# A change to a kernel

A Trainium2 kernel in Tile. Each change is traced through the code before it is run; then its result is given, and at the end why.

## The inputs

From the reference program:

~~~python
D_MODEL = 1024
BATCH = 1
SEQ = 512
DEPTH = 2
CHUNK = 64
N_META = 16
Q_BLOCK = 128
N_A = max(1, DEPTH // 2)
N_B = DEPTH - N_A
N_HEADS = 8
A_HEAD_DIM = D_MODEL // N_HEADS
A_KV_HEADS = 2
IDX_HEADS = 8
IDX_DIM = 64
TOPK_MAX = 256
A_Q = N_HEADS * A_HEAD_DIM
A_KV = A_KV_HEADS * A_HEAD_DIM
A_IDXQ = IDX_HEADS * IDX_DIM
A_SPLITS = [A_Q, A_Q + A_KV, A_Q + 2 * A_KV, A_Q + 2 * A_KV + A_IDXQ,
            A_Q + 2 * A_KV + A_IDXQ + IDX_DIM]
A_IN = A_Q + 2 * A_KV + A_IDXQ + IDX_DIM + IDX_HEADS
B_HEAD_DIM = D_MODEL // (2 * N_HEADS)
B_V_DIM = 2 * B_HEAD_DIM
B_Q = 2 * N_HEADS * B_HEAD_DIM
B_KV = 2 * N_HEADS * B_HEAD_DIM + N_HEADS * B_V_DIM
REL_BUCKETS = 32
REL_MAX_DIST = 128
D_FF = 2816
CONV_W = 3
EPS = 1e-6
NEG_INF = -1e30
FAR_CHUNK = 1 << 30
kernel_name = "yoco_dsa_diffattn_convffn_trunk"
_drawn_inputs = setup_inputs
def setup_inputs(seed: int = 0) -> dict:
    key = jax.random.key(seed)
    ks = jax.random.split(key, 26)
    f32 = jnp.float32
    def nrm(k, shape, scale):
        return jax.random.normal(k, shape, f32) * scale
    def gain(k, shape):
        return 1.0 + 0.05 * jax.random.normal(k, shape, f32)
    return {
        "x": nrm(ks[0], (BATCH, SEQ, D_MODEL), 1.0),
        "meta_tokens": nrm(ks[1], (N_META, D_MODEL), 1.0),
        "rel_table": nrm(ks[2], (REL_BUCKETS, N_HEADS), 0.5),
        "ln_attn_g": gain(ks[3], (DEPTH, D_MODEL)),
        "ln_ffn_g": gain(ks[4], (DEPTH, D_MODEL)),
        "w_in_a": nrm(ks[5], (N_A, D_MODEL, A_IN), D_MODEL ** -0.5),
        "w_o_a": nrm(ks[6], (N_A, A_Q, D_MODEL), A_Q ** -0.5),
        "qn_a": gain(ks[7], (N_A, A_HEAD_DIM)),
        "kn_a": gain(ks[8], (N_A, A_HEAD_DIM)),
        "kv_norm_g": gain(ks[9], (D_MODEL,)),
        "w_kv_b": nrm(ks[10], (D_MODEL, B_KV), D_MODEL ** -0.5),
        "kn_b": gain(ks[11], (B_HEAD_DIM,)),
        "w_q_b": nrm(ks[12], (N_B, D_MODEL, B_Q), D_MODEL ** -0.5),
        "qn_b": gain(ks[13], (N_B, B_HEAD_DIM)),
        "lam_q1": nrm(ks[14], (N_B, B_HEAD_DIM), 0.1),
        "lam_k1": nrm(ks[15], (N_B, B_HEAD_DIM), 0.1),
        "lam_q2": nrm(ks[16], (N_B, B_HEAD_DIM), 0.1),
        "lam_k2": nrm(ks[17], (N_B, B_HEAD_DIM), 0.1),
        "subln_b": gain(ks[18], (N_B, B_V_DIM)),
        "w_o_b": nrm(ks[19], (N_B, N_HEADS * B_V_DIM, D_MODEL), (N_HEADS * B_V_DIM) ** -0.5),
        "w_up": nrm(ks[20], (DEPTH, D_MODEL, 2 * D_FF), D_MODEL ** -0.5),
        "conv_w": nrm(ks[21], (DEPTH, CONV_W, 2 * D_FF), CONV_W ** -0.5),
        "conv_b": nrm(ks[22], (DEPTH, 2 * D_FF), 0.01),
        "w_down": nrm(ks[23], (DEPTH, D_FF, D_MODEL), D_FF ** -0.5),
    }
def setup_inputs(seed=0):
    import zlib
    import numpy as np
    out = dict(_drawn_inputs(seed))
    spreads = {}
    factors = {'qn_a': 4.619,
     'kn_a': 4.793,
     'lam_q1': 200.0,
     'conv_b': 4.514,
     'kn_b': 3.111,
     'qn_b': 3.179,
     'subln_b': 2.944}
    for name, (base, spread) in spreads.items():
        noise = np.random.default_rng([zlib.crc32(name.encode()), seed]).standard_normal(out[name].shape)
        drawn = base * np.exp(spread * noise) if base else spread * noise
        out[name] = __import__('jax').numpy.asarray(drawn.astype(out[name].dtype))
    for name, factor in factors.items():
        out[name] = (out[name] * factor).astype(out[name].dtype)
    return out
~~~

## The kernel

This version passes the check below. Parts that the changes do not touch are left out, as marked.

~~~python
import heapq
import math
import concourse.bass as bass
import concourse.tile as tile
from concourse import mybir
from concourse._compat import with_exitstack
from concourse.masks import make_identity
F32 = mybir.dt.float32
F32R = mybir.dt.float32r
AF = mybir.ActivationFunctionType
OP = mybir.AluOpType
PSUM = bass.MemoryType.PSUM
# ... lines 13 to 15 left out
T = 528
NM = 16
NB = 4
HN = (272, 256)
# ... lines 20 to 27 left out
C_G = 0
# ... lines 29 to 45 left out
    def tile(self, shape, dt, tag, name, bufs=None):
        return self.p.tile(shape, dt, tag=tag, name=name, bufs=self.b[tag])
class Weights:
    RAW = 3
    RING = {"w": 3, "s": 2}
    def __init__(self, nc, pool, par):
        self.nc, self.pool, self.par = nc, pool, par
        self.units, self.loads, self.raw, self.out = [], [], {}, {}
        self.loaded = self.scaled = self.ready = self.taken = self.freed = 0
        self.held = {"w": 0, "s": 0}
        self.sums, self.summed = {}, 0
        self.extra = None
    def add(self, src, n=8, m=128, g=None, lo="v", fold=None):
        self.units.append(("c", (len(self.loads),), n, m, lo))
        self.loads.append((src, n, m, g, fold))
    def add_pair(self, a, b):
        r = (len(self.loads), len(self.loads) + 1)
        for kind in ("G", "S12", "S34", "A22"):
            self.units.append((kind, r, 8, 128, "p" if kind == "A22" else "v"))
        for src in (a, b):
            self.loads.append((src, 8, 128, None, None))
    def load(self):
        src, n, m, g, fold = self.loads[self.loaded]
        raw = self.pool.tile([128, 8, 128], F32, tag="raw", name="raw", bufs=self.RAW)
        dst = raw[:, :n, :m]
        self.nc.sync.dma_start(dst if fold is None else dst.rearrange("p (a k) c -> p a k c", a=fold), src)
        self.raw[self.loaded] = raw
        self.loaded += 1
    def scale(self):
        src, n, m, g, fold = self.loads[self.scaled]
        if g is not None:
# ... lines 77 to 81 left out
    def add_up(self):
        kind, rs = self.units[self.summed][:2]
        if self.ring(kind) == "s":
            g, v = (self.raw[r] for r in rs)
            t = self.extra.tile([128, 8, 128], F32, tag="S", name="S", bufs=2)
            add = self.nc.gpsimd.tensor_tensor
            if kind == "S12":
                add(t[:, 0:4], v[:, 0:4], v[:, 4:8], op=OP.add)
                add(t[:, 4:8], t[:, 0:4], g[:, 0:4], op=OP.subtract)
                self.s2 = t[:, 4:8]
            else:
                add(t[:, 0:4], g[:, 0:4], v[:, 0:4], op=OP.subtract)
                add(t[:, 4:8], g[:, 4:8], self.s2, op=OP.subtract)
            self.sums[self.summed] = t
        self.summed += 1
    def can_add_up(self):
# ... lines 98 to 100 left out
        if self.ring(kind) == "s":
            return self.extra is not None and rs[-1] < self.scaled and len(self.sums) < 2
        return True
    def split(self):
        nc = self.nc
        kind, rs, n, m, lo = self.units[self.ready]
        ring = self.ring(kind)
        pool, tag = (self.pool, "") if ring == "w" else (self.extra, "s")
        if ring == "s":
            r = self.sums.pop(self.ready)
# ... lines 111 to 115 left out
        hi = pool.tile([128, 8, 128], F32R, tag=tag + "hi", name="hi", bufs=self.RING[ring])
        lt = pool.tile([128, 8, 128], F32R, tag=tag + "lo", name="lo", bufs=self.RING[ring])
        nc.scalar.copy(hi[:, :n, :m], r)
        eng = nc.vector if lo == "v" else nc.gpsimd
        eng.tensor_tensor(lt[:, :n, :m], r, hi[:, :n, :m].bitcast(F32), op=OP.subtract)
# ... lines 121 to 123 left out
        self.out[self.ready] = (hi, lt)
        self.held[ring] += 1
        self.ready += 1
    def can_split(self):
# ... lines 128 to 131 left out
        if ring == "s" and self.extra is None:
# ... lines 133 to 160 left out
class Trunk:
# ... lines 162 to 167 left out
    def pool(self, name, bufs=1, space=None):
        kw = {} if space is None else {"space": space}
        return self.tc.tile_pool(name=name, bufs=bufs, **kw)
    def pe(self, us):
        self.clock += us
        if self.bg is not None:
# ... lines 174 to 177 left out
    def poll(self):
        while self.later and self.later[0][0] <= self.clock:
            heapq.heappop(self.later)[2]()
        while self.bg is not None and self.credit > 0:
# ... lines 182 to 190 left out
    def fill(self, us):
        end = self.clock + us
        while self.filler is not None and self.clock < end:
            try:
                if next(self.filler) is False:
# ... lines 196 to 201 left out
    def drain(self):
        while self.filler is not None:
            c = self.clock
            self.fill(1e6)
            assert self.filler is None or self.clock > c, "filler is blocked"
    def run(self, gen):
        for _ in gen:
            self.poll()
    def mm(self, out, w, x, k, s, kw=0, kx=0, m=128, start=0, first=False, last=False):
        c0 = start if s == 0 else 0
# ... lines 212 to 215 left out
        for p, (wi, xi) in enumerate(((0, 0), (0, 1), (1, 0))):
# ... lines 217 to 219 left out
    def lin(self, x, evac, n=8, m=128, start=0, halves=(0, 1), w=None, kw=0, kx=0, done=True, tag="sp"):
        if w is None:
# ... lines 222 to 230 left out
    def halves(self, name):
        return tuple(self.ps.tile([128, 512], F32, tag="one", name=name) for _ in range(2))
# ... lines 233 to 237 left out
    def setup(self):
# ... lines 239 to 255 left out
        for s in (1, 0):
            c = slice(HO[s], HO[s] + HN[s])
# ... lines 258 to 283 left out
    def plan_weights(self):
        a, add = self.a, self.wt.add
        add(a["w_in"][16][:, :, 0:72], m=72)
        for j in range(4):
            add(a["w_in"][12 + j], lo="v" if j < 2 else "p")
        for j in range(8, 12):
            add(a["w_in"][j], lo="p")
        for j in range(8):
            add(a["w_in"][j], lo="p")
        wo = a["w_o_a"].rearrange("(a m) p k c -> a p m k c", m=2)
        for g in range(2):
            for j in range(4):
                add(wo[j][:, :, 4 * g:4 * g + 4, :], lo="p" if g == 0 else "v", fold=2)
        self.plan_ffn(0)
        for p in range(4):
            for src, j, g in self.project_order(p):
                add(a[src][j], g=C_G + 8 * g)
        for m in range(KC):
            add(a["w_o_b"][m][:, 0:6, :], n=6)
        wo = a["w_o_b"].rearrange("(a m) p k c -> a p m k c", m=4)
        for j in range(2):
            add(wo[j][:, :, 6:8, :], fold=4)
        self.plan_ffn(1)
    def project_order(self, p):
        return [("w_kv", p, 2), ("w_kv", 4 + p, 2), ("w_q", p, 3), ("w_q", 4 + p, 3),
                ("w_kv", 8 + 2 * p, 2), ("w_kv", 9 + 2 * p, 2)]
    PARTS = ((0, 6), (6, 12), (12, 17), (17, 22))
    PLAIN = 2
    def plan_ffn(self, l):
        wu, wd = self.a["w_up"][l], self.a["w_down"][l]
        for f in range(NF):
            if f < self.PLAIN:
                for e in range(2):
                    self.wt.add(wu[f + NF * e])
            else:
                self.wt.add_pair(wu[f], wu[f + NF])
            for f0, f1 in self.PARTS:
                if f == (f1 if f1 < NF else NF - 1):
                    for m in range(KC):
                        self.wt.add(wd[m][:, f0:f1, :], n=f1 - f0)
    def table(self, func, after=None):
        src = self.warm[:, 0:1] if after is None else after
        self.nc.scalar.activation(self.warm[:src.shape[0], 1:2], src, func, scale=0.0)
    def lam(self, tmp):
        nc, par = self.nc, self.par
        lam = tmp.tile([128, 4], F32, name="lam")
        junk = tmp.tile([128, 64], F32, name="junk")
        for s in range(2):
            c = C_LAM + 128 * s
            nc.vector.tensor_tensor_reduce(out=junk, in0=par[:, c:c + 64], in1=par[:, c + 64:c + 128],
                                           scale=1.0, scalar=0.0, op0=OP.mult, op1=OP.add,
                                           accum_out=lam[:, s:s + 1])
        nc.scalar.activation(lam[:, 0:2], lam[:, 0:2], AF.Exp)
        nc.vector.tensor_sub(lam[:, 2:3], lam[:, 1:2], lam[:, 0:1])
        nc.vector.tensor_scalar(self.nlam, lam[:, 2:3], 1.0, -LAM_INIT, op0=OP.mult, op1=OP.add)
    HALF_REL = ((0, 512), (512, NREL))
    def bias_table(self, ps, tmp):
        nc = self.nc
        b = ps.tile([128, 1024], F32, tag="sp", name="btab")
        for (c0, c1), oh in zip(self.HALF_REL, self.oh):
            row = tmp.tile([8, T], F32, tag="q", name="brow", bufs=16)
            n = c1 - c0
            nc.tensor.matmul(b[:8, c0:c0 + n], self.tab, oh[:, :n], start=True, stop=True)
            nc.vector.tensor_scalar(row[:, :n], b[:8, c0:c0 + n], -1.0, None, op0=OP.mult)
            nc.gpsimd.dma_start(self.nbias[:, :, c0:c1], row[:, None, :n].to_broadcast([8, 128, n]))
        self.pe(2.2)
        big = tmp.tile([64, 64], F32, name="big")
        nc.gpsimd.memset(big, BIG)
        nc.gpsimd.dma_start(
            bass.AP(tensor=self.nbias.tensor, offset=self.nbias.offset + 127 + 464,
                    ap=[[NREL - 1, 64], [128 * NREL, 8], [1, 64]]), big[:, None, :].to_broadcast([64, 8, 64]))
        nc.gpsimd.dma_start(
            self.mbias, bass.AP(tensor=self.nbias.tensor, offset=self.nbias.offset + 127 + 400,
                                ap=[[NREL - 1, 16], [128 * NREL, 8], [1, 16]]))
    def bias(self, pool, i, h, bufs):
        if i < 0:
            return self.mbias[:, h, :]
        k = n_keys(i)
        t = pool.tile([128, T], F32, tag="nb", name="nb", bufs=bufs)
        self.nc.sync.dma_start(
            t[:, :k], bass.AP(tensor=self.nbias.tensor,
                              offset=self.nbias.offset + h * 128 * NREL + 127 + 528 - k,
                              ap=[[NREL - 1, 128], [1, k]]))
        return t[:, :k]
    def xtile(self, s):
        n = HN[s] + 8 * s
        full = tuple(self.X.tile([128, 8, n], F32R, tag=f"x{w}{s}", name=f"x{w}{s}") for w in "hl")
        return tuple(t[:, :, 8 * s:] for t in full) + full
    def add_h(self, m, ps, s, start=0, whole=False):
        c0 = start if s == 0 else HO[1]
        c1 = T if s == 1 or whole else HN[0]
        self.nc.vector.tensor_tensor(self.h[m][:, c0:c1], ps[:, 240 + c0:240 + c1], self.h[m][:, c0:c1], op=OP.add)
    def norm_sum(self, tmp, s, m, start=0):
        nc = self.nc
        c0, n = (start, HN[s] - start) if s == 0 else (HO[s], HN[s])
        acc = self.acc[s][:, :n]
        if m == 0:
            nc.scalar.activation(acc, self.h[m][:, c0:c0 + n], AF.Square)
        else:
# ... lines 383 to 389 stand in the diff
        w = n // nt
        def stats():
            st = ps.tile([128, 512], F32, tag="one", name="st")
            for c in range(nt):
                nc.tensor.matmul(st[:w, 2 * c:2 * c + 2], self.acc[s][:, c * w:(c + 1) * w], self.ones,
                                 start=True, stop=True)
            r = tmp.tile([128, 16], F32, tag="nr", name="nr", bufs=2)
            nc.scalar.activation(r[:w, 0:2 * nt], st[:w, 0:2 * nt], AF.Sqrt, bias=self.eps[:w], scale=1.0 / D)
            nc.vector.reciprocal(r[:w, 8:8 + 2 * nt], r[:w, 0:2 * nt])
            self.pe(0.214 * nt)
            self.defer(0.5 * gap, lambda: apply(r))
        def apply(r):
            R = ps.tile([128, 512], F32, tag="one", name="R")
            for c in range(nt):
                nc.tensor.transpose(R[:, c * w:(c + 1) * w], r[:w, 8 + 2 * c:9 + 2 * c].to_broadcast([w, 128]),
                                    self.ident[:w, :w])
            self.pe(0.107 * nt)
            dst[s] = self.xtile(s)
            xh, xl = dst[s][:2]
            o = c0 - HO[s]
            for m in range(KC):
                xf = tmp.tile([128, T], F32, tag=self.xx[0], name="nxf", bufs=self.xx[1])
                hm = self.h[m][:, c0:c0 + n]
                if g is None:
                    nc.vector.tensor_tensor(xf[:, :n], hm, R[:, :n], op=OP.mult)
# ... lines 415 to 422 stand in the diff
        st = self.ps.tile([128, 512], F32, tag="one", name="stk")
        rhs = self.ones if groups == 1 else self.ind
        for c in range(6):
            self.nc.tensor.matmul(st[:88, 2 * c:2 * c + 2], sq[:, 88 * c:88 * (c + 1)], rhs, start=True, stop=True)
        self.pe(6 * 0.214)
        return st
    def query_stats(self, sq, rhs, blocks=range(-1, NB)):
        st = self.ps.tile([128, 512], F32, tag="one", name="stq")
        for b in blocks:
            c0, n = q_cols(b)
            c = 2 * b if b >= 0 else 8
            self.nc.tensor.matmul(st[:n, c:c + 2], sq[:, c0:c0 + n], rhs, start=True, stop=True)
        self.pe(len(blocks) * 0.214)
        return st
    def replicate(self, tmp, r, groups):
        nc = self.nc
        R = self.ps.tile([128, 1024], F32, tag="sp", name="Rk")
        if groups > 1:
            w = 128 // groups
            ex = tmp.tile([128, 6, 128], F32, tag="ex", name="ex")
            nc.gpsimd.tensor_scalar(ex[:88].rearrange("p c (g w) -> p c g w", g=groups),
                                    r[:88, :, :, None].to_broadcast([88, 6, groups, w]), 1.0, 1.0,
                                    op0=OP.mult, op1=OP.mult)
        for c in range(6):
            src = r[:88, c, 0:1].to_broadcast([88, 128]) if groups == 1 else ex[:88, c, :]
            nc.tensor.transpose(R[:, 248 + 88 * c:336 + 88 * c], src, self.ident[:88, :88])
        self.pe(6 * 0.107)
        return R[:, 248:776]
    def values(self, vp, vf, tag, dst, bufs=1):
        nc = self.nc
        vt = self.ps.tile([128, 1024], F32, tag="sp", name="vt")
        for c in range(5):
            k0, n = key_chunk(c)
            nc.tensor.transpose(vt[:n, c * 128:(c + 1) * 128], vf[:, k0:k0 + n], self.ident)
        self.pe(5 * 0.107)
        vh = vp.tile([128, 5, 128], F32R, tag=tag + "h", name="vh", bufs=bufs)
        vl = vp.tile([128, 5, 128], F32R, tag=tag + "l", name="vl", bufs=bufs)
        for n, c0, c1 in ((128, 0, 4), (16, 4, 5)):
            v = vt[:n, 128 * c0:128 * c1].rearrange("p (c d) -> p c d", d=128)
            nc.scalar.copy(vh[:n, c0:c1], v)
            nc.vector.tensor_tensor(vl[:n, c0:c1], v, vh[:n, c0:c1].bitcast(F32), op=OP.subtract)
        dst.append((vh, vl))
    def mixer_a(self):
        nc, par = self.nc, self.par
        self.xx, self.tm = ("xx", 8), ("tm", 3)
        with self.pool("ap") as ap:
            A = {"ap": ap, "ps": self.ps, "x": [None, None]}
            self.start_a(A)
            self.index_a(A)
            self.attend_a(A)
    def start_a(self, A):
        nc, ap, ps, x = self.nc, A["ap"], A["ps"], A["x"]
        wt = self.wt
        self.tab = ap.tile([32, 8], F32, name="tab")
        nc.scalar.dma_start(self.tab, self.a["table"])
        self.oh = []
        for c0, c1 in self.HALF_REL:
            self.oh.append(ap.tile([32, T], F32, tag="q", name="oh", bufs=16))
            nc.scalar.dma_start(self.oh[-1][:, :c1 - c0], self.a["onehot"][:, c0:c1])
        for s in (1, 0):
            c0, n = HO[s], HN[s]
            sq = []
            for j in range(4):
                t = ap.tile([128, 2, 272], F32, tag="q", name="nsq", bufs=16)
                nc.scalar.activation(t[:, :, :n], self.hall[:, 2 * j:2 * j + 2, c0:c0 + n], AF.Square)
                sq.append(t)
            for a, b in ((0, 1), (2, 3), (0, 2)):
                nc.vector.tensor_tensor(sq[a][:, :, :n], sq[a][:, :, :n], sq[b][:, :, :n], op=OP.add)
            nc.vector.tensor_tensor(self.acc[s], sq[0][:, 0, :n], sq[0][:, 1, :n], op=OP.add)
            self.norm(ap, s, x, C_G)
            if s == 1:
                self.flush()
                wt.pump()
        jobs = [(ps.tile([128, 1024], F32, tag="sp", name="lin"), wt.take(), m, c)
                for m, c in ((72, 0), (128, NM))]
        jobs.append((self.halves("linh"), wt.take(), 128, NM))
        self.run(self.lin_many(x, jobs, 1))
        self.flush()
        self.run(self.lin_many(x, jobs, 0))
        kp, qp, qp1 = (j[0] for j in jobs)
# ... lines 503 to 508 left out
        for b in (0, 64):
            nc.vector.tensor_tensor(klst[b:b + 64], kp[0:64, 240:768], kst[0:64].bitcast(F32), op=OP.subtract)
# ... lines 511 to 519 left out
        def evac(p):
            for e in range(2):
# ... lines 522 to 527 left out
                for u, o, n, c in parts:
                    src = u[a:a + 64, o:o + n]
                    nc.scalar.copy(t[a:a + 64, c:c + n], src)
                    nc.vector.tensor_tensor(t[b:b + 64, c:c + n], src, t[a:a + 64, c:c + n].bitcast(F32),
                                            op=OP.subtract)
                qi.append(t)
# ... lines 534 to 540 left out
    def index_a(self, A):
# ... lines 542 to 545 left out
        def kv():
            for j in range(2):
# ... lines 548 to 560 left out
                def apply(kg, r):
# ... lines 562 to 566 left out
                    nc.gpsimd.tensor_tensor(kl, kg, kh.bitcast(F32), op=OP.subtract)
                    A["k"].append((kh, kl))
# ... lines 569 to 578 left out
        for i in (3, 2, 1, 0):
            K = n_keys(i)
            W[i] = ap.tile([128, K], F32, name=f"W{i}")
            for h in range(8):
# ... lines 583 to 585 left out
                for k0, k1 in self.spans(K):
                    o = ps.tile([128, 512], F32, tag="one", name="is")[:, :k1 - k0]
# ... lines 588 to 634 left out
    def queries_a(self, A, g):
        nc, ap, ps = self.nc, A["ap"], A["ps"]
        rq = A["rq"][g] = ap.tile([128, 4, 40], F32, name=f"rq{g}")
        def evac(p, hh):
# ... lines 639 to 644 left out
            nc.vector.scalar_tensor_tensor(ql, src, self.gs[:, 0:1], qh.bitcast(F32), op0=OP.mult, op1=OP.subtract)
            A["q"].append((qh, ql))
            self.defer(1.5, lambda: stats(sq, hh))
        def stats(sq, hh):
# ... lines 649 to 651 left out
            if hh == 3:
                for n, c0, c1 in ((128, 0, 32), (16, 32, 40)):
                    v = rq[:n, :, c0:c1]
# ... lines 655 to 662 left out
    def attend_a(self, A):
# ... lines 664 to 681 left out
        def prep(j):
# ... lines 683 to 691 left out
            else:
                while A["M"][i] is None:
# ... lines 694 to 700 left out
        def score(j):
# ... lines 702 to 712 left out
            for k0, k1 in self.spans(K):
                s = ps.tile([128, 512], F32, tag="one", name="sa")[:nq, :k1 - k0]
                for p, (q, k) in enumerate(((qh, kh), (qh, kl), (ql, kh))):
# ... lines 716 to 733 left out
        def wo(g):
# ... lines 735 to 745 left out
            for a in range(3):
                if a:
                    w.append(self.wt.take())
# ... lines 749 to 755 left out
            w.append(self.wt.take())
# ... lines 757 to 763 left out
        self.after_h1 = lambda: self.norm(ap, 1, self.next_x, C_G + 8)
# ... lines 765 to 771 left out
            normalise(j - 1)
            self.fill(self.GAP_A)
        normalise(3)
        for u, (g, i) in enumerate(units):
            (c0, nq), K = q_cols(i), n_keys(i)
            chunks = [4] + list(range(i + 1))
            nch = len(chunks)
            vh, vl = A["v"][g]
            pv = None
            pend = None
            if u + 1 < len(units) and units[u + 1][0] == 1 and g == 0:
                self.drain()
                self.filler = wo(0)
            if g == 1 and u == 5:
                og[1] = [tuple(self.X.tile([128, 8, HN[s]], F32R, tag=f"x{w}{s}", name=f"x{w}{s}") for w in "hl")
                         for s in range(2)]
            for t in range(max(nch + 1, 5)):
                j = 4 * (u + 1) + t
                if t < 4:
                    prep(j + 1)
                    score(j)
                if 1 <= t <= 4:
                    normalise(j - 1)
                if pend is not None:
                    ci, c, nk, ph, pl = pend
                    if pv is None:
                        pv = ps.tile([128, 512], F32, tag="one", name="pv")
                    for p, (v, pp) in enumerate(((vh, ph), (vh, pl), (vl, ph))):
                        nc.tensor.matmul(pv[:, :4 * nq], v[:nk, c, :], pp[:nk, :, :nq],
                                         start=(ci == 0 and p == 0), stop=(ci == nch - 1 and p == 2))
                    self.pe(3 * mm_cost(4 * nq))
                    pend = None
                if t < nch:
                    c = chunks[t]
                    k0, nk = key_chunk(c)
                    pt = ps.tile([128, 4, 128], F32, tag="one", name="pt")
                    for hh in range(4):
                        nc.tensor.transpose(pt[:nk, hh, :nq], P[4 * u + hh][0][:nq, k0:k0 + nk],
                                            self.ident[:nq, :nq])
                    self.pe(4 * 0.107)
                    ph = ap.tile([128, 4, 128], F32R, tag="ph", name="ph", bufs=2)
                    pl = ap.tile([128, 4, 128], F32R, tag="pl", name="pl", bufs=2)
                    nc.scalar.copy(ph[:nk, :, :nq], pt[:nk, :, :nq])
                    nc.vector.tensor_tensor(pl[:nk, :, :nq], pt[:nk, :, :nq], ph[:nk, :, :nq].bitcast(F32),
                                            op=OP.subtract)
                    pend = (t, c, nk, ph, pl)
                elif t == nch:
                    s = int(i >= 2)
                    d0 = c0 - HO[s]
                    src = pv[:, :4 * nq].rearrange("p (h q) -> p h q", q=nq)
                    oh, ol = (z[:, 0:4, d0:d0 + nq] for z in og[g][s])
                    nc.scalar.copy(oh, src)
                    nc.vector.tensor_tensor(ol, src, oh.bitcast(F32), op=OP.subtract)
                    finished.add((g, i))
                    if u == len(units) - 1:
                        j0 = 4 * u + 3
                        self.table(AF.Sqrt, P[j0][1][:, 2:3])
                self.fill(self.GAP_A)
            if g == 1 and i == 2:
                self.filler = self.chain(self.filler, wo(1))
        self.drain()
        self.flush()
    GAP_A = 0.85
    @staticmethod
    def chain(*gens):
        for g in gens:
            if g is not None:
                yield from g
    def ffn(self, l):
        nc, par, ps = self.nc, self.par, self.ps
        st0 = 0 if l == 0 else 12
        t0 = 0 if l == 0 else NM
        n = T - t0
        wt, x = self.wt, self.next_x
        cb = C_CONV + l * 176
        cnt = [0]
        self.xx, self.tm = ("ah", 8), ("c1", 2)
        mid = (st0 + T) // 2
        N = T - mid
        with self.pool("fp") as fp:
# ... lines 852 to 876 stand in the diff
            def product(w, wk, xs, xk, c0):
                out = ps.tile([128, 512], F32, tag="one", name="pr")[:, :N]
                for k in range(4):
                    for p, (wi, xi) in enumerate(((0, 0), (0, 1), (1, 0))):
                        nc.tensor.matmul(out, w[wi][:, wk + k, :], xs[xi][:, xk + k, c0:c0 + N],
                                         start=(k == 0 and p == 0), stop=(k == 3 and p == 2))
                    self.pe(3 * mm_cost(N))
                    self.poll()
                return out
            def up_pair(f):
                def small(name):
                    return fp.tile([128, 264], F32, tag="p", name=name, bufs=8)[:, :N]
                def add(out, p, q, eng=nc.vector):
                    eng.tensor_tensor(out, p, q, op=OP.add)
                x0, x1 = x[0][2:], x[1][2:]
                ug, uv = (fp.tile([128, T], F32, tag=t, name=t, bufs=1 + (t == "uv")) for t in ("ug", "uv"))
                G = wt.take()
                P1 = product(G, 0, x0, 0, st0)
                p1 = small("p1")
                nc.scalar.copy(p1, P1)
                P2 = product(G, 4, x0, 4, st0)
                wt.done()
                add(ug[:, st0:mid], P2, p1)
                S12 = wt.take()
                P5 = product(S12, 0, TT[0], 0, 0)
                p5 = small("p5")
                nc.scalar.copy(p5, P5)
                P6 = product(S12, 4, TT[1], 0, 0)
                wt.done("s")
                u2 = small("u2")
                add(u2, P6, p1)
                u4 = small("u4")
                add(u4, u2, p5, nc.gpsimd)
                S34 = wt.take()
                P7 = product(S34, 0, TT[2], 0, 0)
                u3 = small("u3")
                add(u3, P7, u2)
                add(uv[:, mid:T], u3, p5, nc.gpsimd)
                P3 = product(S34, 4, x1, 4, mid - 264)
                wt.done("s")
                add(ug[:, mid:T], P3, u4)
                evac(ug, f, 0, 0)
                A22 = wt.take()
                P4 = product(A22, 0, TT[3], 0, 0)
                wt.done()
                add(uv[:, st0:mid], P4, u3)
                evac(uv, f, 1, 0)
            def evac(u, f, e, off=240):
                j = f + NF * e
                w0, w1, w2, b = (par[:, cb + 44 * q + j:cb + 44 * q + j + 1] for q in range(4))
                t = fp.tile([128, T], F32, tag=f"c{e}", name=f"c{e}", bufs=2)
                nc.scalar.activation(t[:, :n], u[:, off + t0:off + T], AF.Identity, bias=b, scale=w2)
                for d, w in ((1, w1), (2, w0)):
                    z = d if l == 0 else 0
                    nc.vector.scalar_tensor_tensor(t[:, z:n], u[:, off + t0 + z - d:off + T - d], w, t[:, z:n],
                                                   op0=OP.mult, op1=OP.add)
                conv[e] = t
                if e == 1:
                    c = conv[0]
                    nc.scalar.activation(c[:, :n], c[:, :n], AF.Silu)
                    nc.vector.tensor_tensor(c[:, :n], c[:, :n], t[:, :n], op=OP.mult)
                    ah = fp.tile([128, T], F32R, tag="ah", name="ah", bufs=8)
                    al = fp.tile([128, T], F32R, tag="al", name="al", bufs=8)
# ... lines 940 to 951 stand in the diff
                    u = fp.tile([128, T], F32, tag="uv", name="u", bufs=2)
                    nc.scalar.copy(u[:, st0:272], out[0][:, st0:272])
                    nc.scalar.copy(u[:, 272:T], out[1][:, 0:256])
                    evac(u, j // 2, j % 2, 0)
                else:
                    evac(out, j // 2, j % 2)
                wt.done()
            def part(t, c0, c1, o):
                return t[c0 == 272][:, 0:c1 - c0] if isinstance(t, tuple) else t[:, o:o + c1 - c0]
            def block(t, w, f, k, cols, first, last):
                for p, (wi, ai) in enumerate(((0, 0), (0, 1), (1, 0))):
                    for c0, c1, o in cols:
                        nc.tensor.matmul(part(t, c0, c1, o), w[wi][:, k, :], acts[f][ai][:, c0:c1],
                                         start=(first and p == 0), stop=(last and p == 2))
                for c0, c1, o in cols:
                    self.pe(3 * mm_cost(c1 - c0))
                self.poll()
            cols = ((272, 528, 512), (0, 272, 240)) if l == 0 else ((0, 512, 0),)
            def add(t, m, cols, squares):
                for c0, c1, o in cols:
                    hv = self.h[m][:, t0 + c0:t0 + c1]
                    nc.vector.tensor_tensor(hv, part(t, c0, c1, o), hv, op=OP.add)
                    if squares:
                        self.norm_sum(fp, int(c0 == 272), m)
            def down(f0, f1):
                last = f1 == NF
                squares = last and l == 0
                nf = f1 - f0
                def new():
                    cnt[0] += 1
                    if cnt[0] % 2:
                        t = ps.tile([128, 1024], F32, tag="sp", name="dn")
                    elif l == 1:
                        t = ps.tile([128, 512], F32, tag="one", name="dn")
                    else:
                        t = self.halves("dn")
                    return t, wt.take()
                groups = [(0, 1), (2,), (3,), (4,), (5,), (6, 7)] if last else [(m,) for m in range(KC)]
                for grp in groups:
                    tw = [new() for _ in grp]
                    passes = [[c] for c in cols] if squares and grp == (6, 7) else [cols]
                    if grp == (6, 7) and l == 1:
                        for (t, w), m in zip(tw, grp):
                            for k in range(nf):
                                block(t, w, f0 + k, k, cols, k == 0, k == nf - 1)
                            finish(t, m)
                        continue
                    for ci, cc in enumerate(passes):
                        for k in range(nf):
                            for t, w in tw:
                                block(t, w, f0 + k, k, cc, k == 0, k == nf - 1)
                        for (t, w), m in zip(tw, grp):
                            add(t, m, cc, squares)
                            if l == 1 and last:
                                nc.sync.dma_start(self.out[m * 128:(m + 1) * 128, :], self.h[m][:, NM:T])
                            if ci == len(passes) - 1:
                                wt.done()
                        if squares and grp == (6, 7) and ci == 0:
                            self.norm(fp, 1, self.next_x)
            def finish(t, m):
                add(t, m, cols, False)
                nc.sync.dma_start(self.out[m * 128:(m + 1) * 128, :], self.h[m][:, NM:T])
                wt.done()
            if l == 0:
                self.next_x = [None, None]
            sums()
            for f in range(1, NF):
                if f >= self.PLAIN:
                    up_pair(f)
                for e in range(2 if f < self.PLAIN else 0):
                    if (f, e) != (1, 0):
                        self.run(self.lin(x, lambda u, f=f, e=e: evac(u, f, e), start=st0, tag="sp"))
                for f0, f1 in self.PARTS[:-1]:
                    if f == f1:
                        down(f0, f1)
            if l == 0:
                self.table(AF.Sqrt, conv[0][:, 0:1])
            down(*self.PARTS[-1])
            self.flush()
            wt.extra = None
    def mixer_b(self):
        self.xx, self.tm = ("xx", 4), ("tm", 2)
        with self.pool("bp") as bp:
            self.bp = bp
            self.norm(bp, 0, self.next_x)
            self.xb = self.next_x
            self.unit = -1
            self.att = [{"of": None} for _ in range(4)]
            self.run(self.project(0))
            self.lam(bp)
            self.filler = self.chain(self.project(1), self.project(2), self.project(3), self.wo_first())
            self.fill(self.LEAD_B)
            self.next_x = [None, None]
            self.attend_b()
            self.finish_out(3, (0,))
            self.drain()
            self.flush()
            self.split_out(3, (0,))
            self.run(self.wo_last(0))
            for _ in range(2):
                self.wt.done()
    def project(self, p):
        nc, bp, par, x, r = self.nc, self.bp, self.par, self.xb, self.att[p]
        kg, sqs, st = {}, {}, {}
        rq = r["rq"] = bp.tile([128, 4, 20], F32, tag="rq", name="rq", bufs=2)
        rk = bp.tile([128, 3, 24], F32, tag="rk", name="rk", bufs=1)
        def evac_k(src, m):
            src = src[:, 240:768]
            kg[m] = bp.tile([128, T], F32, tag="kg", name="kg", bufs=2)
            sq = bp.tile([128, T], F32, tag="sq", name="sq", bufs=2)
            nc.scalar.activation(sq, src, AF.Square)
            nc.scalar.mul(kg[m], src, par[:, C_KB:C_KB + 1])
            self.defer(1.5, lambda: stats_k(m, sq))
        def stats_k(m, sq):
            st = self.token_stats(sq, 2)
            nc.vector.tensor_copy(rk[:88, 0, 12 * m:12 * m + 12], st[:88, 0:12])
        def evac_q(src, m):
            src = src[:, 240:768]
            sq = bp.tile([128, T], F32, tag="sq", name="sq", bufs=2)
            for e in range(2):
                a, b = 64 * e, 64 - 64 * e
                t = bp.tile([128, T], F32R, tag="qst", name="qst", bufs=6)
                gs = self.gs[a:a + 64, 1:2]
                nc.scalar.mul(t[a:a + 64], src[a:a + 64], gs)
                if e == 1:
                    nc.scalar.activation(sq, src, AF.Square)
                nc.vector.scalar_tensor_tensor(t[b:b + 64], src[a:a + 64], gs, t[a:a + 64].bitcast(F32),
                                               op0=OP.mult, op1=OP.subtract)
                r["q", m, e] = t
            self.defer(1.5, lambda: stats_q(m, sq))
        def stats_q(m, sq):
            st = self.query_stats(sq, self.ind)
            nc.vector.tensor_copy(rq[:, 3, 8 * m:8 * m + 8], st[:, 0:8])
            nc.vector.tensor_copy(rq[:16, 3, 16 + 2 * m:18 + 2 * m], st[:16, 8:10])
            if m == 1:
                roots()
        def roots():
            for n, c0, c1 in ((128, 0, 16), (16, 16, 20)):
                v = rq[:n, :, c0:c1]
                nc.scalar.activation(v[:, 0], v[:, 3], AF.Sqrt, bias=self.eps[:n], scale=1.0 / 64)
            nc.scalar.activation(rk[:88, 1], rk[:88, 0], AF.Sqrt, bias=self.eps[:88], scale=1.0 / 64)
            for n, c0, c1 in ((128, 0, 16), (16, 16, 20)):
                v = rq[:n, :, c0:c1]
                nc.vector.reciprocal(v[:, 1], v[:, 0])
            nc.vector.reciprocal(rk[:88, 2], rk[:88, 1])
            if p >= 2:
                self.finish_roots(p - 2)
            self.table(AF.Exp, rk[:88, 2, 0:1])
            for m in range(2):
                self.defer(1.5 + 2.0 * m, lambda m=m: apply_k(m))
        def apply_k(m):
# ... lines 1103 to 1106 left out
            for e in range(2):
# ... lines 1108 to 1111 left out
                nc.vector.tensor_tensor(kl[a:a + 64], kg[m][a:a + 64], t[a:a + 64].bitcast(F32), op=OP.subtract)
# ... lines 1113 to 1120 left out
        if p == 0:
            w = [self.wt.take() for _ in range(2)]
            t = [self.ps.tile([128, 1024], F32, tag="sp", name="lin") for _ in range(2)]
# ... lines 1124 to 1145 left out
    def attend_b(self):
        nc, bp, ps = self.nc, self.bp, self.ps
        units = self.UNITS
        N = len(units)
        order = [(u, i, m) for u, (p, e, s) in enumerate(units) for job in self.JOBS[s] for i, ms in job for m in ms]
        pos = {k: j for j, k in enumerate(order)}
# ... lines 1152 to 1175 left out
        def scores(u, i, ms):
# ... lines 1177 to 1184 left out
            if both:
                tile_ = ps.tile([128, 512], F32, tag="one", name="sb")
            for m in ms:
# ... lines 1188 to 1199 left out
                for k0, k1 in self.spans(K):
                    if both:
                        o = tile_[:nq, K * m:K * (m + 1)]
# ... lines 1203 to 1212 left out
                dst = r["ss"][:nq, 0, c:c + 1] if m == 0 else sm[:nq, 5:6]
                nc.scalar.activation(xx[:nq, :K], xx[:nq, :K], AF.Exp, bias=sm[:nq, w + 1:w + 2], scale=-1.0,
                                     accum_out=dst)
                xs.append(xx)
# ... lines 1217 to 1227 left out
        def open_pair(p):
            r = self.att[p]
            for _ in range(1000):
# ... lines 1231 to 1234 left out
            r["of"] = bp.tile([128, 2, T], F32, tag="of", name="of", bufs=4)
        def stage(u):
            if u >= N:
# ... lines 1238 to 1254 left out
        for _ in stage(0):
            self.fill(G)
        for u, (p, e, s) in enumerate(units):
# ... lines 1258 to 1264 left out
            for t in range(len(chunks) + 1):
                next(nxt, None)
                self.fill(0.5 * G)
                if pend is not None:
                    c, ph, pl, q0 = pend
                    nk = key_chunk(c)[1]
                    if pv is None:
                        pv = ps.tile([128, 512], F32, tag="one", name="pv")
                    for z, (v, y) in enumerate(((vh, ph), (vh, pl), (vl, ph))):
# ... lines 1274 to 1276 left out
                if t < len(chunks):
# ... lines 1278 to 1292 left out
                    nc.vector.tensor_tensor(pl[:nk, q0:n], pt[:nk, q0:n], ph[:nk, q0:n].bitcast(F32), op=OP.subtract)
# ... lines 1294 to 1297 left out
            for _ in nxt:
                self.fill(0.5 * G)
        self.unit = N
# ... lines 1301 to 1305 left out
    def finish_sums(self, p, halves=(1, 0)):
        nc, bp, r = self.nc, self.bp, self.att[p]
        of, ss = r["of"], r["ss"]
# ... lines 1309 to 1318 left out
        for n, c0, c1 in ((128, 2 * i0 + 2, 2 * i1 + 2), (16, 0, 2)):
            if n == 16 and 0 not in halves:
                continue
            v = ss[:n, :, c0:c1]
            nc.vector.scalar_tensor_tensor(v[:, 2], v[:, 0], EPS, v[:, 0], op0=OP.mult, op1=OP.mult)
            nc.vector.scalar_tensor_tensor(v[:, 2], v[:, 1], 1.0 / 128, v[:, 2], op0=OP.mult, op1=OP.add)
    def finish_roots(self, p, halves=(1, 0)):
        nc, r = self.nc, self.att[p]
        of, ss = r["of"], r["ss"]
        i0, i1 = (0 if 0 in halves else 2), (NB if 1 in halves else 2)
        for n, c0, c1 in ((128, 2 * i0 + 2, 2 * i1 + 2), (16, 0, 2)):
            if n == 16 and 0 not in halves:
                continue
            v = ss[:n, :, c0:c1]
# ... lines 1333 to 1346 left out
        for j, (s, e) in enumerate((s, e) for s in halves for e in range(2)):
            self.defer(1.5 + 0.7 * j, lambda e=e, s=s: scale(e, s))
    def split_out(self, p, halves=(1, 0)):
        nc = self.nc
        for s in halves:
            dst = self.y[s][0][:, 2 * p:2 * p + 2, :]
            src = self.att[p]["of"][:, :, HO[s]:HO[s] + HN[s]]
            nc.scalar.copy(dst, src)
            nc.gpsimd.tensor_tensor(self.y[s][1][:, 2 * p:2 * p + 2, :], src, dst.bitcast(F32), op=OP.subtract)
# ... lines 1356 to 1359 left out
    def wo_first(self):
# ... lines 1361 to 1379 left out
        self.ws = [self.wt.take() for _ in range(2)]
        yield from self.wo_last(1)
        self.norm(self.bp, 1, self.next_x, C_G + 32)
# ... lines 1383 to 1444 left out
~~~

## The check

Each version is built for the chip and then run in the instruction-level simulator with its race detector on. The run must end, and the outputs must be finite and agree with the reference within bounds. A version can fail by a data race, a semaphore race, a deadlock, NaN or inf, wrong values, a read of memory that it has not written, or a refusal by the build. The simulator fills memory that was never written with NaN and refuses most reads of bytes that still belong to an earlier tile. Tile gives a tile its slot at its first write; tiles of one tag take their slots in the order in which the code first writes them, while other ready work may be reordered; a deadlock over slots is found when the kernel is built.

## Change 1, to the kernel above

~~~diff
--- before.py
+++ after.py
@@ -383,7 +383,7 @@
             sq = tmp.tile([128, T], F32, tag=self.tm[0], name="nsq", bufs=self.tm[1])
             nc.scalar.activation(sq[:, :n], self.h[m][:, c0:c0 + n], AF.Square)
             nc.vector.tensor_tensor(acc, acc, sq[:, :n], op=OP.add)
-    def norm(self, tmp, s, dst, g=None, start=0, gap=1.0):
+    def norm(self, tmp, s, dst, g=None, start=0, gap=1.0, keep=None):
         nc, ps = self.nc, self.ps
         c0, n = (start, HN[s] - start) if s == 0 else (HO[s], HN[s])
         nt = 2 if s == 1 else 4
@@ -415,8 +415,10 @@
                 else:
                     nc.vector.scalar_tensor_tensor(xf[:, :n], hm, self.par[:, g + m:g + m + 1], R[:, :n],
                                                    op0=OP.mult, op1=OP.mult)
+                if keep is not None:
+                    keep.append(xf)
                 nc.scalar.copy(xh[:, m, o:o + n], xf[:, :n])
-                eng = nc.vector if m % 3 == 0 else nc.gpsimd
+                eng = nc.vector if m % 2 == 0 else nc.gpsimd
                 eng.tensor_tensor(xl[:, m, o:o + n], xf[:, :n], xh[:, m, o:o + n].bitcast(F32), op=OP.subtract)
         self.defer(gap, stats)
     def token_stats(self, sq, groups):
@@ -852,25 +854,32 @@
             acts, conv = {}, {}
             wt.extra = fp
             TT = [tuple(fp.tile([128, 4, 264], F32R, name=f"T{w}{j}") for w in "hl") for j in range(4)]
+            B, xf = {}, []
+            def pair_tile(name):
+                return fp.tile([128, T], F32, tag="al", name=name, bufs=8)[:, :2 * N].rearrange("p (k c) -> p k c", k=2)
+            def join(c0, c1, o0):
+                for g in range(2):
+                    for r in range(2):
+                        if (g, r) not in B:
+                            B[g, r] = pair_tile("b")
+                        k = slice(4 * r + 2 * g, 4 * r + 2 * g + 2)
+                        hi, lo = (x[1][2 + z][:, k, c0:c1].bitcast(F32) for z in range(2))
+                        nc.gpsimd.tensor_tensor(B[g, r][:, :, o0:o0 + c1 - c0], hi, lo, op=OP.add)
             def sums():
                 for z in range(2):
                     nc.scalar.copy(x[1][2 + z][:, :, 0:8], x[0][2 + z][:, :, 264:272])
-                def tile_(tag):
-                    return fp.tile([128, T], F32, tag=tag, name="b", bufs=8)[:, :2 * N].rearrange(
-                        "p (k c) -> p k c", k=2)
+                join(mid - 264, 8, 0)
+                def sub(out, p, q):
+                    nc.gpsimd.tensor_tensor(out, p, q, op=OP.subtract)
                 for g in range(2):
-                    b = {}
-                    for r in range(2):
-                        for c in range(2):
-                            k = slice(4 * r + 2 * g, 4 * r + 2 * g + 2)
-                            hi, lo = ((x[0][2 + z][:, k, st0:mid] if c == 0 else x[1][2 + z][:, k, mid - 264:264])
-                                      for z in range(2))
-                            t = b[r, c] = tile_("ah")
-                            (nc.vector if c else nc.gpsimd).tensor_tensor(t, hi.bitcast(F32), lo.bitcast(F32), op=OP.add)
-                    t = [tile_("al") for _ in range(4)]
-                    terms = ((b[0, 1], b[0, 0]), (b[1, 1], t[0]), (b[1, 1], b[0, 1]), (b[1, 0], t[1]))
-                    for j, (p, q) in enumerate(terms):
-                        nc.vector.tensor_tensor(t[j], p, q, op=OP.subtract)
+                    t = [pair_tile("t") for _ in range(4)]
+                    for kk in range(2):
+                        sub(t[0][:, kk], B[g, 0][:, kk], xf[2 * g + kk][:, :N])
+                    sub(t[1], B[g, 1], t[0])
+                    for kk in range(2):
+                        sub(t[3][:, kk], xf[4 + 2 * g + kk][:, :N], t[1][:, kk])
+                    sub(t[2], B[g, 1], B[g, 0])
+                    for j in range(4):
                         hi, lo = (TT[j][z][:, 2 * g:2 * g + 2, :N] for z in range(2))
                         nc.scalar.copy(hi, t[j])
                         nc.vector.tensor_tensor(lo, t[j], hi.bitcast(F32), op=OP.subtract)
@@ -940,12 +949,13 @@
                     nc.scalar.copy(ah[:, :n], c[:, :n])
                     nc.vector.tensor_tensor(al[:, :n], c[:, :n], ah[:, :n].bitcast(F32), op=OP.subtract)
                     acts[f] = (ah, al)
-            self.norm(fp, 0, x, C_G + 8 * (1 if l == 0 else 4), st0)
+            self.norm(fp, 0, x, C_G + 8 * (1 if l == 0 else 4), st0, keep=xf)
             first = [(ps.tile([128, 1024], F32, tag="sp", name="lin"), wt.take(), 128, st0) for _ in range(2)]
             first.append((self.halves("linh"), wt.take(), 128, st0))
             wt.pump()
             self.run(self.lin_many(x, first, 1))
             self.flush()
+            join(8, 264, 272 - mid)
             self.run(self.lin_many(x, first, 0))
             for j, (out, *_) in enumerate(first):
                 if isinstance(out, tuple):
~~~

### Trace

1. The hunks, in the diff's order.
- `norm` signature: adds `keep=None`; no buffer is touched.
- `norm.apply`: appends each `xf` (SBUF, tag `self.xx[0]`) to `keep`. The `xl` subtraction runs on VectorE for even m and on GpSimd for odd m.
- `ffn` helpers: `B`, `xf`, `pair_tile` (tag "al", bufs 8) and `join` (GpSimd adds of the hi/lo halves of `x[1]` into four B tiles).
- `sums`: the "ah" temporaries go. The copies of `x[0]` are replaced by the kept `xf`, all subtractions move to GpSimd, and eight `t` tiles (four per g) sit in tag "al".
- The tail: `norm(..., keep=xf)`, and `join(8, 264, 272 - mid)` after `self.flush()`. No PSUM bank or hand-written semaphore changes.

2. Engine change in `norm`. `xf`, `xh` and `xl` are all SBUF, so GpSimd and VectorE may both touch them. The values are the same whichever engine subtracts. Nothing fails here.

3. Shapes for l = 0: st0 = 0, mid = 264, N = 264. `join(8, 264, 8)` fills B columns 8 to 263, and `join(0, 8, 0)` fills 0 to 7. For l = 1: st0 = 12, mid = 270, N = 258. `join(8, 264, 2)` fills 2 to 257, and `join(6, 8, 0)` fills 0 to 1. The full `x[1]` tile is 264 wide and its column q is token 264 + q, so B begins at token mid both times. Every B column is written before a subtraction reads it. A pair tile takes 2N ≤ 528 columns, which fits T.

4. Is `xf[..][:, :N]` the right span? `xf` holds n = 272 - st0 columns from token st0: 272 ≥ 264 and 260 ≥ 258. Its columns 0 to N-1 are tokens st0 to mid-1, the span the old `b[r, 0]` took. In f32, `xf` agrees with hi + lo to rounding.

5. Do the terms match? The old ones were t0 = b01 - b00, t1 = b11 - t0, t2 = b11 - b01 and t3 = b10 - t1. The new ones are `B[g,0] - xf[2g+kk]`, `B[g,1] - t0`, `B[g,1] - B[g,0]` and `xf[4+2g+kk] - t1`. Here k = 4r + 2g + kk, so the algebra is unchanged. All operands are SBUF F32 or bitcast F32, legal on GpSimd.

6. Do the column-0:8 copies in `sums` disturb the earlier join? The early join reads columns 8 to 263 of `x[1]`, and the ScalarE copy writes 0 to 7. The second join reads 0 to 7 after that copy by a tracked dependency. That suspicion closes.

7. Slots of tag "ah" in `fp`. `self.xx, self.tm = ("ah", 8), ("c1", 2)` makes the eight `xf` of `norm(fp, 0, x, ...)` eight "ah" tiles, one per m. bufs is 8, so they fill the tag. Before, each was finished after its `xl` subtraction. Now each has one more reader, in `sums`: `sub(t[0][:, kk], B[g, 0][:, kk], xf[2 * g + kk][:, :N])` for m = 0 to 3, and the `t[3]` line for m = 4 to 7. The earliest of these extra reads is the first `t[0]` subtraction at g = 0, kk = 0. No "ah" slot is free before it.

8. Who wants an "ah" slot meanwhile? `first` holds three jobs, evacuated in the loop `for j, (out, *_) in enumerate(first)` before `sums()` is called. j = 0 gives `evac(out, 0, 0)`, j = 1 gives `evac(out, 0, 1)`, j = 2 gives f = 1, e = 0. At j = 1, e == 1, so the code creates `ah` and `al` for `acts[0]`. It writes `nc.scalar.copy(ah[:, :n], c[:, :n])`, then the VectorE `al` subtraction that reads `ah`. The `ah` copy is the ninth "ah" tile and must wait for an `xf` to be released.

9. Could that merely be a delay, with `sums` work overtaking? The first `t[0]` subtraction needs B, whose remaining pieces come from `x[0]`, `x[1]` and the joins, none of which read `acts[0]`. By data alone it could go first. It is, however, also the first write of a tile of tag "al".

10. The order of first writes in tag "al", by hand: B[0,0], B[0,1], B[1,0] and B[1,1] from `join(8, 264, ...)`, then `acts[0]`'s `al` from j = 1, then t0, t1, t3 and t2 of g = 0. Tiles of one tag are first written in the code's order. So t0 (sixth) cannot get its slot before `acts[0].al` (fifth) is first written, even though three "al" slots are still empty.

11. The cycle: `acts[0].al` reads `acts[0].ah`, whose copy waits for a free "ah" slot. The first one freed is xf[0]'s, and its last reader is t0's first write. That write stands behind `acts[0].al` in tag "al". Each waits on the next. Does any other "ah" tile release a slot? The printed `ffn` uses "ah" only for `xf` and `ah`, and every kept `xf` has a reader in `sums` at or after t0. Nothing breaks the ring.

12. Did the passing code have this? There `xf` ended with `norm`, so `acts[0].ah` got a slot before `sums`, and the old "ah" temporaries came after it in the code. The kept list and the B tiles in "al" are what tie the two tags together.

13. The remaining place is "al" capacity: four B + `acts[0].al` + four t = 9 for 8 slots at g = 0. t2 could take t0's slot once t0's own copies and reader t1 are done, and those do not need t2. For g = 1, B[0,*] and the old t tiles are released. A strict rotation would be another matter, but `pv` in `attend_a` stays live across more "one" tiles than PSUM's eight banks allow in a rotation, so slots are taken from whatever is free. No second fault follows.

14. Weighing: arithmetic, spans and operands hold. The slot cycle between "ah" and "al" is present at the first feed-forward layer on every schedule that keeps each tag's first-write order. It should be found when the kernel is built, as a deadlock over slots, before any value is computed.

Verdict before the run: it deadlocks (chance of passing: 4 in 100).

### Result

The version deadlocked.

~~~text
DeadlockException: Deadlock detected!
Tile ah_3650 (needed by I-3652, InstTensorCopy from kernel.py::949) is waiting for a slot of tag 'ah' (without tag= or offset=, a tile's tag is its name) of pool 'fp' (bufs=8); all of that tag's slots are held by nxf_3477, nxf_3481, nxf_3485, nxf_3489, nxf_3493, nxf_3497, nxf_3501, nxf_3505.
Tile hi_3851 (needed by I-3853, InstTensorCopy from kernel.py::118) is waiting for a slot of tag 'shi' of pool 'fp' (bufs=2); all of that tag's slots are held by hi_3658, hi_3662.
Tile hi_3924 (needed by I-3926, InstTensorCopy from kernel.py::118) is waiting for a slot of tag 'hi' (without tag= or offset=, a tile's tag is its name) of pool 'weights' (bufs=3); all of that tag's slots are held by hi_3681, hi_3788, hi_3900.
Tile raw_4039 (needed by I-4040, InstDMACopy from kernel.py::71) is waiting for a slot of tag 'raw' (without tag= or offset=, a tile's tag is its name) of pool 'weights' (bufs=3); all of that tag's slots are held by raw_3685, raw_3892, raw_3904.
Tile S_3894 (needed by I-3895, InstTensorTensor from kernel.py::89) is waiting for a slot of tag 'S' (without tag= or offset=, a tile's tag is its name) of pool 'fp' (bufs=2); all of that tag's slots are held by S_3668, S_3671.
If the tiles on a line above must be live at the same time, raise bufs= for their tag or give some of them another tag.
  line 1451, in kernel: with tile.TileContext(nc) as tc:
~~~

## Trying a fix

Steps 7 to 11 found this. The message's ah_3650 is `acts[0]`'s `ah`; the eight holders nxf_3477 to nxf_3505 are the kept `xf`. The later lines queue behind it. A repair must put the reads in `sums` before the first `evac`, which adds no buffer.

~~~diff
--- before.py
+++ after.py
@@ -958,4 +958,5 @@
             join(8, 264, 272 - mid)
             self.run(self.lin_many(x, first, 0))
+            sums()
             for j, (out, *_) in enumerate(first):
                 if isinstance(out, tuple):
@@ -1025,5 +1026,4 @@
             if l == 0:
                 self.next_x = [None, None]
-            sums()
             for f in range(1, NF):
                 if f >= self.PLAIN:
~~~

With `sums()` first, tag "al" is first written by four B tiles, eight t tiles, then `acts[0]`'s `al`. At g = 0 the count is 4 + 4 = 8; g = 1 gets slots as B and t readers finish, with no need of `acts[0]`. Every `xf` is then released before `ah` needs its slot. `sums` takes no weight or PSUM tile, and its list `x` is already filled. The `first` outputs only live longer. A hidden value or left-out scheduling fault is the remaining risk. Chance of passing: 90 in 100.

The patched version passed the check.

The run confirms that the ring over slots is gone and that the outputs agree; the patched version was not run on a chip. The patch cures the fault and keeps the whole change. It gives up having the evacuations written ahead of `sums`, so PSUM outputs may be held longer. "must put the reads in `sums` before the first `evac`" is too strict: a place before j = 1 precedes `ah`, and a separate tag for the kept tiles is another mend if SBUF has room. "The later lines queue behind it" is a guess resting on left-out lines.

## Why change 1 failed

The rule that decides the case is the check's own: tiles of one tag are first written in code order, so an early read cannot overtake when its output tile queues behind a tile that depends on the slot to be freed. The message shows only the "ah" half of the ring; the "al" half is drawn from the code and that rule. Before the change each `xf` had its last reader inside `norm`, so its slot came free without any work from `sums`.

On a chip. The build stops while the instructions are being ordered, so no program exists and nothing reaches a chip.

The trace in hindsight. The forecast of a deadlock was right, and steps 7 to 11 decided it.

Step 10 miscounts: "three "al" slots are still empty". With four B tiles placed and `acts[0]`'s `al` unwritten, 8 - 4 = four are empty; the order still blocks t[0].

Step 1 says that in `sums` "all subtractions move to GpSimd"; the `lo` subtraction stays on VectorE, as the diff's last unchanged line of that loop shows. What it calls "copies of `x[0]`" were additions of its hi and lo halves.

Step 6 says that the second join reads columns 0 to 7 of `x[1]`. That holds for l = 0; for l = 1 it reads only columns 6 and 7, as step 3 has it. The dependency on the copy is there in both layers.

Step 12 names the B tiles in "al" as part of what ties the two tags. The ring does not need them: it needs the kept `xf`, and t[0], which was in "al" before the change too, queued behind `acts[0]`'s `al`.

Step 13's remark that `pv` "stays live across more "one" tiles than PSUM's eight banks allow" rests on left-out lines (`spans`, the order of units).

To carry over. When a change keeps a tile alive for a later reader, list the tiles of its tag that the code writes first before that reader and that would have to wait for the kept slot. Then check that neither the reader's inputs nor its output tile's turn in its own tag depends on one of them.
